# A change to a kernel

A Trainium2 kernel in Tile for eight cores. Each change is traced through the code before it is run; then its result is given, and at the end why.

## The inputs

From the reference program:

~~~python
D_MODEL = 2048
BATCH = 1
SEQ = 256
DEPTH = 1
N_META = 16
HEAD_DIM = 64
MIX_WIDTH = D_MODEL
RWKV_WIDTH = MIX_WIDTH // 2
SB_WIDTH = MIX_WIDTH - RWKV_WIDTH
RWKV_HEADS = RWKV_WIDTH // HEAD_DIM
SB_HEADS = SB_WIDTH // HEAD_DIM
DECAY_LORA = 64
ICLR_LORA = 64
GATE_LORA = 160
RWKV_COLS = 3 * RWKV_WIDTH + DECAY_LORA + ICLR_LORA + GATE_LORA
SB_COLS = 3 * SB_WIDTH
IN_COLS = RWKV_COLS + SB_COLS
D_FF = ((8 * D_MODEL // 3 + 255) // 256) * 256
CONV_WIDTH = 3
SB_BLOCK = 128
DEEPNORM_ALPHA = (2.0 * DEPTH) ** 0.25
DEEPNORM_BETA = (8.0 * DEPTH) ** -0.25
LN_EPS = 1e-5
GN_EPS = 64e-5
RMS_EPS = 1e-6
kernel_name = "hymba_rwkv7_stickbreak_deepnorm_convffn"
_first_inputs = setup_float32
_narrow_inputs = setup_float32
~~~

The reference program's inputs, by name, type and shape, before any split over the cores:

~~~text
x: bfloat16 [1, 256, 2048]
meta_tokens: bfloat16 [16, 2048]
emb_ln_g: bfloat16 [2048]
emb_ln_b: bfloat16 [2048]
w_in: bfloat16 [1, 2048, 6432]
rwkv_mu: bfloat16 [1, 3360]
rwkv_w0: bfloat16 [1, 1024]
rwkv_w2: bfloat16 [1, 64, 1024]
rwkv_a0: bfloat16 [1, 1024]
rwkv_a2: bfloat16 [1, 64, 1024]
rwkv_g2: bfloat16 [1, 160, 1024]
rwkv_k_k: bfloat16 [1, 1024]
rwkv_k_a: bfloat16 [1, 1024]
rwkv_r_k: bfloat16 [1, 16, 64]
rwkv_gn_g: bfloat16 [1, 1024]
rwkv_gn_b: bfloat16 [1, 1024]
sb_norm_g: bfloat16 [1, 1024]
w_out: bfloat16 [1, 2048, 2048]
ln1_g: bfloat16 [1, 2048]
ln1_b: bfloat16 [1, 2048]
ffn_w_up: bfloat16 [1, 2048, 11264]
ffn_conv_w: bfloat16 [1, 3, 5632]
ffn_conv_b: bfloat16 [1, 5632]
ffn_w_down: bfloat16 [1, 5632, 2048]
ln2_g: bfloat16 [1, 2048]
ln2_b: bfloat16 [1, 2048]
~~~

## The kernel

This version passes the check below. Parts that the changes do not touch are left out, as marked.

~~~python
import math
import ml_dtypes
import numpy as np
import concourse.bass as bass
import concourse.tile as tile
from concourse import mybir
AF = mybir.ActivationFunctionType
OP = mybir.AluOpType
BF = mybir.dt.bfloat16
F32 = mybir.dt.float32
GR = [list(range(8))]
T = 272
T0 = 14
N1 = T - T0
ALPHA = 2.0 ** 0.25
LAM = math.exp(-0.5)
CH = [(0, 96), (96, 192), (192, 272)]
D_FF = 5632
FF = 704
def input_shard_spec():
    A = ("core_a", "core_b", "hbm")
    return {
        "rwkv_w0": (None, A), "rwkv_a0": (None, A), "rwkv_k_k": (None, A), "rwkv_k_a": (None, A),
        "rwkv_gn_g": (None, A), "rwkv_gn_b": (None, A), "sb_norm_g": (None, A),
        "rwkv_w2": (None, None, A), "rwkv_a2": (None, None, A), "rwkv_g2": (None, None, A),
        "rwkv_r_k": (None, A, None), "w_out": (None, None, A),
        "ffn_conv_w": (None, None, A), "ffn_conv_b": (None, A), "ffn_w_down": (None, A, None),
    }
class _Consts:
    def __init__(self):
        self.cols, self.off, self.n = [], {}, 0
    def add(self, name, a):
        b = np.zeros((128, a.shape[1]), np.float32)
        b[: a.shape[0]] = a
        self.off[name] = (self.n, a.shape[1])
        self.cols.append(b)
        self.n += a.shape[1]
    def table(self):
        return np.concatenate(self.cols, axis=1)
def _consts():
    i = np.arange(128)
    c = _Consts()
    blk = (i[:, None] // 64 == i[None, :] // 64).astype(np.float32)
    c.add("blk", blk)
    c.add("cen", np.eye(128) - blk / 64)
    c.add("blk64", blk / 64)
    c.add("ntri", -(i[:, None] >= i[None, :]).astype(np.float32))
    c.add("nones", -np.ones((128, 128)))
    s = np.arange(96)
    su = (s[:, None] < s[None, :]).astype(np.float32)
    iu = (s[:, None] <= s[None, :]).astype(np.float32)
    off = lambda m: ((s[:, None] // (2 * m) == s[None, :] // (2 * m)) & (s[:, None] // m % 2 == 1) & (s[None, :] // m % 2 == 0)).astype(np.float32)
    c.add("m2", np.concatenate([-su, -off(1)], axis=1))
    c.add("m3", np.concatenate([iu, su, iu], axis=1))
    c.add("lv1t", off(1).T + np.eye(96))
    c.add("id4", np.concatenate([np.eye(96)] * 4, axis=1))
    for m in (2, 4, 8, 16, 32, 64):
        c.add("lv%d" % m, off(m) + np.eye(96))
    sel = np.zeros((128, 64))
    for p in range(128):
        for t in range(2):
            sel[p, t * 32 + 2 * (p % 16) + t] = -1
    c.add("sel", sel)
    f = _Consts()
    f.add("avg8", (i[:, None] // 8 == i[None, :] // 8) / 8.0)
    f.add("avg4", (i[:, None] % 32 == i[None, :] % 32) / 4.0)
    return c, f
HOP, SPAN = 0.18, 0.15
def _schedule(tasks, banks, start):
    names = list(tasks)
    users = {n: [] for n in names}
    readers = {}
    for n in names:
        for q in tasks[n]["needs"]:
            users[q].append(n)
        for x in tasks[n]["reads"]:
            readers.setdefault(x, set()).add(n)
    rank = {}
    def crit(n):
        if n not in rank:
            rank[n] = min(tasks[n]["cost"].values()) + tasks[n]["bias"] + max([crit(u) + HOP for u in users[n]], default=0.0)
        return rank[n]
    for n in names:
        crit(n)
    free, done, eng = dict(start), {}, {}
    slots = {t: [None] * k for t, k in banks.items()}
    nxt = {t: 0 for t in banks}
    order, left = [], set(names)
    def slot_free(tile):
        if tile is None:
            return 0.0
        r = readers[tile]
        return max(done[q] for q in r) + HOP if all(q in done for q in r) else None
    def place(n):
        t = tasks[n]
        if any(q not in done for q in t["needs"]):
            return None
        at, use, tags = t["at"], dict(nxt), []
        for x in t["opens"]:
            best = None
            for tag, k in banks.items():
                if use[tag] - nxt[tag] >= k:
                    continue
                f = slot_free(slots[tag][use[tag] % k])
                if f is not None and (best is None or f < best[0]):
                    best = (f, tag)
            if best is None:
                return None
            at = max(at, best[0])
            tags.append(best[1])
            use[best[1]] += 1
        opts = []
        for e, c in t["cost"].items():
            s = max([at, free.get(e, 0.0)] + [done[q] + (0.0 if eng[q] == e else HOP) for q in t["needs"]])
            opts.append((s + c, s, e))
        f, s, e = min(opts)
        return s, e, f, tags
    while left:
        cand = {}
        for n in sorted(left):
            p = place(n)
            if p:
                cand.setdefault(p[1], []).append((p[0], -rank[n], n, p))
        picks = []
        for e, l in cand.items():
            lo = min(l)[0]
            picks.append(min((x for x in l if x[0] <= lo + SPAN), key=lambda x: (x[1], x[0])))
        s, _, n, (s, e, f, tags) = min(picks)
        free[e], done[n], eng[n] = f, f, e
        for x, tag in zip(tasks[n]["opens"], tags):
            slots[tag][nxt[tag] % banks[tag]] = x
            nxt[tag] += 1
        left.remove(n)
        order.append((s, len(order), n, e, tags))
    return [(n, e, tags, s) for s, _, n, e, tags in sorted(order)]
def kernel(tc, ins, outs):
    _kernel(tc, ins, outs)
def _kernel(tc, ins, outs, dbg=None):
    nc = tc.nc
    V, S, G, P = nc.vector, nc.scalar, nc.gpsimd, nc.tensor
    out = outs[0]
    cb, cf = _consts()
    tab = nc.inline_tensor(cb.table().astype(ml_dtypes.bfloat16), name="ctab")
    tabf = nc.inline_tensor(cf.table().astype(np.float32), name="ftab")
    with tc.sbuf_pool(name="sb", bufs=1) as pool, tc.psum_pool(name="ps", bufs=1) as pp, tc.manual_schedule():
        def sb(name, shape, dt=BF, tag=None, bufs=None):
            if tag is None:
                return pool.tile(shape, dt, name=name)
            return pool.tile(shape, dt, name=name, tag=tag, bufs=bufs)
        def ps(shape=(128, 512), dt=F32, tag="ps"):
            return pp.tile(list(shape), dt, name=tag, tag=tag, bufs={"ps": 4, "pz": 2, "pj": 2}[tag])
        def dump(name, ap):
            if dbg is not None and name in dbg:
                nc.sync.dma_start(out=dbg[name][:], in_=ap)
        X01 = sb("X01", [128, 2, 2048], tag="xf", bufs=1)
        x0, x1 = X01[:, 0, :], X01[:, 1, :]
        nc.sync.dma_start(out=x0, in_=ins["x"][0, 0:128, :])
        nc.sync.dma_start(out=x1, in_=ins["x"][0, 128:256, :])
        xm = sb("xm", [128, 256])
        rA, rB, rC, rD = sb("rA", [32, 128]), sb("rB", [32, 128]), sb("rC", [64, 128]), sb("rD", [32, 128])
        nc.scalar.dma_start(out=xm[:], in_=ins["meta_tokens"][:, :].rearrange("t (c f) -> (t c) f", f=256))
        nc.scalar.dma_start(out=rA[0:16, :], in_=ins["emb_ln_g"][:].rearrange("(k p) -> k p", p=128))
        nc.scalar.dma_start(out=rA[16:32, :], in_=ins["emb_ln_b"][:].rearrange("(k p) -> k p", p=128))
        CF = sb("cf", [128, cf.n], F32)
        nc.sync.dma_start(out=CF[:], in_=tabf[:, :])
        pid = nc.sync.partition_id()
        pidv = nc.vector.partition_id()
        pidg = nc.gpsimd.partition_id()
        S.preload_act_table_set("natural_log_exp_and_others")
        w_in = ins["w_in"][0]
        wl = sb("wl", [128, 16, 288], tag="wl", bufs=1)
        nc.sync.dma_start(out=wl[:], in_=w_in[:, 3072:3360].rearrange("(k p) n -> p k n", p=128))
        W = {}
        Wall = sb("Wall", [128, 6, 16, 128], tag="big", bufs=1)
        CB = sb("cb", [128, cb.n])
        def loadw(n, o):
            W[n] = Wall[:, len(W)]
            nc.sync.dma_start(out=W[n], in_=w_in[:, bass.ds(pid * 128 + o, 128)].rearrange("(k p) n -> p k n", p=128))
        C = lambda n: CB[0:96 if n[0] in "ml" else 128, cb.off[n][0]: cb.off[n][0] + cb.off[n][1]]
        Cf = lambda n: CF[:, cf.off[n][0]: cf.off[n][0] + cf.off[n][1]]
        idt = sb("idt", [128, 128])
        ident = idt[:]
        G.memset(ident, 1.0)
        G.affine_select(ident, ident, [[1, 128]], OP.is_equal, 0.0, base=0, channel_multiplier=-1)
        V.memset(rB[:], 0.0)
        V.memset(rC[:], 0.0)
        V.memset(rD[:], 0.0)
        onef = sb("onef", [1, 1], F32)
        V.memset(onef[:], 1.0)
        eps = sb("eps", [128, 5], F32)
        V.memset(eps[:, 0:1], 1e-5)
        V.memset(eps[:, 1:2], 64e-5)
        V.memset(eps[:, 2:3], 1e-6)
        V.memset(eps[:, 4:5], 40.0)
        V.memset(eps[:, 3:4], 8 * math.log(2.0))
        mu = ins["rwkv_mu"]
        w2a2 = sb("w2a2", [128, 128])
        G.dma_start(out=rB[0:3, :], in_=mu[0, 0:3072].rearrange("(k c) -> k c", c=1024)[:, bass.ds(pidg * 128, 128)])
        G.dma_start(out=rB[3:5, :], in_=mu[0, 3072:3328].rearrange("(k p) -> k p", p=128))
        for r, n in ((5, "rwkv_w0"), (6, "rwkv_a0"), (7, "rwkv_k_k"), (8, "rwkv_k_a")):
            G.dma_start(out=rB[r:r + 1, :], in_=ins[n][0:1, :])
        G.dma_start(out=rB[9:10, 0:32], in_=mu[0:1, 3328:3360])
        G.dma_start(out=w2a2[0:64, :], in_=ins["rwkv_w2"][0])
        G.dma_start(out=w2a2[64:128, :], in_=ins["rwkv_a2"][0])
        nc.sync.dma_start(out=CB[:], in_=tab[:, :])
        G.memset(Wall[0:1, 0, 0, 0:1], 0.0)
        rows = [(rC[0:16, :], ins["ln1_g"][0, :].rearrange("(k p) -> k p", p=128)), (rC[16:32, :], ins["ln1_b"][0, :].rearrange("(k p) -> k p", p=128))]
# ... lines 208 to 211 left out
        rows.append((rC[55:56, 0:64], ins["ffn_conv_b"][0:1, 640:704]))
        rows.append((rC[56:58, :], ins["ln1_g"][0, bass.ds(pid * 256, 256)].rearrange("(k p) -> k p", p=128)))
        for n, o in (("k", 1024), ("r", 0), ("sq", 3360), ("sk", 4384), ("v", 2048), ("sv", 5408)):
            loadw(n, o)
# ... lines 216 to 228 left out
        def load_up():
            G.memset(wu[0:1, 0, 0:1], 0.0)
            G.memset(wu[0:1, 0, 768:769], 0.0)
            nc.sync.dma_start(out=wu[:, :, 0:704], in_=w_up[:, bass.ds(pid * FF, FF)].rearrange("(k p) n -> p k n", p=128))
            nc.sync.dma_start(out=wu[:, :, 768:1024], in_=w_up[:, bass.ds(pid * FF + D_FF, 256)].rearrange("(k p) n -> p k n", p=128))
        st = sb("st", [128, 9, 6], F32)
        mv = sb("mv", [128, 3, 2], F32)
        rstd = sb("rstd", [128, 3], F32)
        nmr = sb("nmr", [128, 3], F32)
        def rs_nm(i):
            S.activation(rstd[:, i:i + 1], mv[:, i, 1:2], AF.Ln, bias=eps[:, 0:1])
            S.activation(rstd[:, i:i + 1], rstd[:, i:i + 1], AF.Exp, scale=-0.5)
        def nrm(i, *aps):
            V.scalar_tensor_tensor(nmr[:, i:i + 1], mv[:, i, 0:1], -1.0, rstd[:, i:i + 1], OP.mult, OP.mult)
            for ap in aps:
                V.tensor_scalar(ap, ap, rstd[:, i:i + 1], nmr[:, i:i + 1], OP.mult, OP.add)
        hTf = sb("hT", [128, 16, T + 2], tag="hT", bufs=1)
        hT = hTf[:, :, 2:T + 2]
        TP = 288
# ... lines 248 to 297 left out
        KT = ((0, 3), (3, 6), (6, 9), (9, 13), (13, 16))
# ... lines 299 to 349 left out
        def allgather(dst, src, pat="R p f -> S p R f"):
            with tc.collective(replica_groups=GR, shared_outs=[dst], sems=1) as cc:
                (r,) = cc.sems
                inc = cc.remote_dma_broadcast_einops(dst, src, remote_sem=r, repeat=pat)
                cc.wait_inc(r, inc, acquire=[dst])
        def proj(a, w, lo, n, ks=range(16)):
            for k in ks:
                P.matmul(a[0:n, 0:T], lhsT=w[:, k, lo:lo + n], rhs=hT[:, k, :], start=k == 0, stop=k == 15)
            return a
        def mixa(t, a, i, n, eng):
            if eng == "act":
                S.activation(t[0:n, 0:T], a[0:n, 0:T], AF.Identity, scale=omm[0:n, i:i + 1])
            else:
                V.tensor_scalar(t[0:n, 0:T], a[0:n, 0:T], omm[0:n, i:i + 1], None, OP.mult)
        def mixb(t, a, i, n, o=None):
            o = t if o is None else o
            m = colB[0:n, i:i + 1] if i < 5 else colD[0:n, 4:5]
            V.scalar_tensor_tensor(o[0:n, 1:T], a[0:n, 0:T - 1], m, t[0:n, 1:T], OP.mult, OP.add)
# ... lines 368 to 372 left out
        VK = (0, 128, 144)
# ... lines 374 to 383 left out
        GN = ((128, 128), (256, 32))
# ... lines 385 to 416 left out
        E = sb("E", [128, 3, 97], F32)
# ... lines 418 to 431 left out
        KR = sb("KR", [128, 2, TP])
        BK = sb("BK", [128, 2, TP])
# ... lines 434 to 438 left out
        LG = sb("LG", [128, 8, 2, 34])
        LGf = LG[:].rearrange("p r a t -> p r (a t)")
        gate_cc = tc.collective(replica_groups=GR, shared_outs=[LGf], sems=1)
        gcc = gate_cc.__enter__()
        vm32 = sb("vm32", [128, T], F32)
# ... lines 444 to 446 left out
        HD = HS = (slice(0, 64), slice(64, 128))
        CS = [(0, 96), (96, 192), (192, 288)]
        LV = (2, 4, 8, 16, 32, 64)
        R3 = range(3)
        B, tasks, fns = {}, {}, {}
        def step(name, cost, needs, fn, opens=(), reads=(), at=0.0, bias=0.0):
            tasks[name] = dict(cost=cost, needs=needs.split(), at=at, opens=opens, reads=reads, bias=bias)
            fns[name] = fn
        PE, DV, AC, PO = (lambda c: {"P": c}), (lambda c: {"V": c}), (lambda c: {"S": c}), (lambda c: {"G": c})
        CP = lambda n: {"S": 0.09 + n / 1370, "V": 0.07 + n / 960}
        def copy(e, o, i):
            (S.copy if e == "S" else V.tensor_copy)(o, i)
        def proj4(key, w, j, rhs=None):
            proj(B[key], W[w], 0, 128, range(j, j + 4))
# ... lines 461 to 469 left out
        def vt_mm(e):
            for i in R3:
                P.matmul(B["vt"][:, 128 * i:128 * i + 128], lhsT=svT[:, VK[i]:VK[i] + 128], rhs=ident, start=True, stop=True)
        step("vtm", PE(0.2), "svT", vt_mm, opens=("vt",))
        step("vtc", CP(384), "vtm", lambda e: copy(e, vt[:].rearrange("p a b -> p (a b)"), B["vt"][:, 0:384]), reads=("vt",))
        def gg_mm(e):
            a = B["gg"]
            P.matmul(a[:, 0:T], lhsT=g2[:, 0, :], rhs=LG[:, :, 0, :], start=True, stop=False)
            P.matmul(a[:, 0:T], lhsT=g2[0:32, 1, :], rhs=LG[0:32, :, 1, :], start=False, stop=True)
        def g_send(e):
            inc = gcc.remote_dma_broadcast_einops(LGf, lgo[:].rearrange("p a t -> p (a t)"), remote_sem=gcc.sems[0], repeat="R p f -> S p R f")
            gcc.wait_inc(gcc.sems[0], inc, acquire=[LGf])
            gate_cc.__exit__(None, None, None)
            load_up()
# ... lines 484 to 490 left out
        def scores(a, d, st):
            P.matmul(a[:, 0:T], lhsT=kT[d, 0:128], rhs=qT[d, :], start=True, stop=False)
            P.matmul(a[:, T:T + 144], lhsT=kT[d, 128:256], rhs=qT[d, 128:T], start=False, stop=False)
            P.matmul(a[:, T + 144:W1], lhsT=kT[d, 144:272], rhs=qT[d, 256:T], start=False, stop=st)
        def mask(t):
            d = t[:, 0:2 * T].rearrange("p (a q) -> p a q", a=2)[:, :, 0:128]
            G.affine_select(d, d, [[0, 2], [1, 128]], OP.is_gt, 0.0, base=0, channel_multiplier=-1)
            l = t[:, T + 144:W1]
            G.affine_select(l, l, [[1, 16]], OP.is_gt, 0.0, base=112, channel_multiplier=-1)
            G.affine_select(l, l, [[0, 16]], OP.is_ge, 0.0, base=-112, channel_multiplier=1)
        def tri(h):
            a = B["z%d" % h]
            scores(a, HD[h], False)
            s1, s2 = s0[h][:, T:T + 144], s0[h][:, T + 144:W1]
            P.matmul(a[:, 0:T], lhsT=C("ntri"), rhs=s0[h][:, 0:T], start=False, stop=False)
            P.matmul(a[:, 128:T], lhsT=C("nones"), rhs=s1, start=False, stop=False)
            P.matmul(a[:, 256:T], lhsT=C("nones"), rhs=s2, start=False, stop=False)
            P.matmul(a[:, T:W1], lhsT=C("ntri"), rhs=s0[h][:, T:W1], start=False, stop=False)
            P.matmul(a[:, T + 128:T + 144], lhsT=C("nones"), rhs=s2, start=False, stop=True)
        def po_mm(h):
            d, po = HD[h], B["po"]
            P.matmul(po[d, 0:T], lhsT=vt[:, 0, d], rhs=A0[h][:, 0:T], start=True, stop=False)
            P.matmul(po[d, 128:T], lhsT=vt[:, 1, d], rhs=A0[h][:, T:T + 144], start=False, stop=False)
            P.matmul(po[d, 256:T], lhsT=vt[:, 2, d], rhs=A0[h][:, T + 144:W1], start=False, stop=True)
        for h in range(2):
            H = str(h)
# ... lines 517 to 520 left out
            step("smax" + H, DV(0.52), "aln" + H, lambda e, h=h: V.tensor_tensor(s0[h][:, 0:W1], B["c%d" % h][:, 0:W1], ee[h][:], OP.max), reads=("c" + H,))
            step("msk" + H, PO(0.85), "smax" + H, lambda e, h=h: mask(s0[h]))
            step("tri" + H, PE(0.75), "msk" + H, lambda e, h=h: tri(h), opens=("z" + H,))
            step("att" + H, AC(0.41), "tri" + H, lambda e, h=h: S.activation(A0[h][:, 0:W1], B["z%d" % h][:, 0:W1], AF.Exp), reads=("z" + H,))
            step("amk" + H, PO(0.85), "att" + H, lambda e, h=h: mask(A0[h]))
        step("po0", PE(0.33), "amk0 vtc", lambda e: po_mm(0), opens=("po",))
        step("po1", PE(0.33), "amk1 po0", lambda e: po_mm(1))
# ... lines 528 to 542 left out
        U = sb("U", [128, 8, 2, N1 + 2], tag="wl", bufs=1)
# ... lines 544 to 549 left out
        NX = [sb("nx%d" % c, [96, 2, 2, 96]) for c in R3]
        XT = [sb("xt%d" % c, [96, 2, 96])[:] for c in R3]
        XN = [NX[c][:, :, 1, :] for c in R3]
        GA = [sb("ga%d" % c, [96, 2, 3, 96]) for c in R3]
        TK = [sb("tk%d" % c, [96, 3 if c else 2, 128]) for c in R3]
        RH = [sb("rh%d" % c, [96, 128]) for c in R3]
        TV = sb("tv", [96, 3, 128])
        PB = {}
        def g1mm(c):
            a, b = CS[c]
            for h in range(2):
                d, pq = HS[h], B["g%d%d" % (c, h)]
                P.matmul(pq[0:96, 0:96], lhsT=BK[d, 0, a:b], rhs=KR[d, 0, a:b], start=True, stop=True)
                P.matmul(pq[0:96, 96:192], lhsT=KR[d, 0, a:b], rhs=BK[d, 0, a:b], start=True, stop=True)
        def g1id(c):
            nf = NX[c][:].rearrange("p h s t -> p (h s) t")
            if c == 0:
                V.tensor_tensor(nf, nf, C("id4")[0:96].rearrange("p (s t) -> p s t", s=4), OP.add)
            else:
                G.affine_select(nf, nf, [[0, 4], [1, 96]], OP.not_equal, 1.0, base=0, channel_multiplier=-1)
        def toks(c):
            a, b = CS[c]
            for i, x in enumerate((BK[:, 0, :], BK[:, 1, :], KR[:, 0, :])[:3 if c else 2]):
                P.matmul(B["tk%d" % c][0:96, 128 * i:128 * i + 128], lhsT=x[:, a:b], rhs=ident, start=True, stop=True)
        def tokv(e):
            for c, (a, b) in enumerate(CS):
                P.matmul(B["tv"][0:96, 128 * c:128 * c + 128], lhsT=vm[:, a:b], rhs=C("cen"), start=True, stop=True)
        def gram2(c):
            a, b = CS[c]
            for h in range(2):
                d, pq = HS[h], B["h%d%d" % (c, h)]
                P.matmul(pq[0:96, 0:96], lhsT=BK[d, 0, a:b], rhs=KR[d, 1, a:b], start=True, stop=True)
                P.matmul(pq[0:96, 96:288], lhsT=BK[d, 1, a:b], rhs=KR[d, :, a:b], start=True, stop=True)
        def pq_mm(c, li):
            for h in range(2):
                P.matmul(B["q%d" % c][0:96, h * 96:h * 96 + 96], lhsT=NX[c][:, h, 0, :], rhs=XN[c][:, h, :], start=True, stop=True)
        def pb_mask(c, li):
            PB[c] = sb("pb%d_%d" % (li, c), [96, 2, 96], BF, "pb%d" % c, 2)
            V.tensor_tensor(PB[c][:], B["q%d" % c][0:96, 0:192].rearrange("p (h t) -> p h t", h=2), C("lv%d" % LV[li]).unsqueeze(1).broadcast_to([96, 2, 96]), OP.mult)
        def pr_mm(c, li):
            pr, pb, x = B["r%d" % c], PB[c], XT[c]
            for h in range(2):
                if li < 5:
                    P.matmul(pr[0:96, h * 192:h * 192 + 96], lhsT=x[:, h, :], rhs=pb[:, h, :], start=True, stop=True)
                    P.matmul(pr[0:96, h * 192 + 96:h * 192 + 192], lhsT=pb[:, h, :], rhs=x[:, h, :], start=True, stop=True)
                else:
                    P.matmul(pr[0:96, h * 96:h * 96 + 96], lhsT=pb[:, h, :], rhs=x[:, h, :], start=True, stop=True)
        def lv_copy(e, c, li):
            pr = B["r%d" % c]
            if li < 5:
                x = sb("x%d_%d" % (li, c), [96, 2, 2, 96], BF, "xl%d" % c, 2)
                copy(e, x[:].rearrange("p h z t -> p (h z t)"), pr[0:96, 0:384])
                XN[c], XT[c] = x[:, :, 0, :], x[:, :, 1, :]
            else:
                x = sb("x%d_%d" % (li, c), [96, 2, 96])
                copy(e, x[:].rearrange("p h t -> p (h t)"), pr[0:96, 0:192])
                XT[c] = x[:]
        def rhv(c):
            for h, d in enumerate(HS):
                P.matmul(B["rh%d" % c][0:96, d], lhsT=GA[c][:, h, 1, :], rhs=TV[:, c, d], start=True, stop=True)
        step("tokv", PE(0.2), "vmB vm0", tokv, opens=("tv",))
        step("tv", CP(384), "tokv", lambda e: copy(e, TV[:].rearrange("p a b -> p (a b)"), B["tv"][0:96, 0:384]), reads=("tv",))
        for c in R3:
            D = str(c)
            step("g" + D, PE(0.2), "", lambda e, c=c: g1mm(c), opens=("g%d0" % c, "g%d1" % c))
            for h in range(2):
                step("gm%d%d" % (c, h), DV(0.27), "g" + D, lambda e, c=c, h=h: V.tensor_tensor(NX[c][:, h].rearrange("p s t -> p (s t)"), B["g%d%d" % (c, h)][0:96, 0:192], C("m2"), OP.mult), reads=("g%d%d" % (c, h),))
            step("id" + D, DV(0.27) if c == 0 else PO(0.47), "gm%d0 gm%d1" % (c, c), lambda e, c=c: g1id(c))
            step("xt" + D, DV(0.17), "id" + D, lambda e, c=c: V.tensor_tensor(XT[c], NX[c][:, :, 0, :], C("lv1t").unsqueeze(1).broadcast_to([96, 2, 96]), OP.mult))
            step("tok" + D, PE(0.2), "", lambda e, c=c: toks(c), opens=("tk" + D,))
            step("tk" + D, CP(384 if c else 256), "tok" + D, lambda e, c=c: copy(e, TK[c][:].rearrange("p a b -> p (a b)"), B["tk%d" % c][0:96, 0:384 if c else 256]), reads=("tk" + D,))
            step("gr" + D, PE(0.26), "KR1", lambda e, c=c: gram2(c), opens=("h%d0" % c, "h%d1" % c))
            for h in range(2):
                step("gn%d%d" % (c, h), DV(0.37), "gr" + D, lambda e, c=c, h=h: V.tensor_tensor(GA[c][:, h].rearrange("p s t -> p (s t)"), B["h%d%d" % (c, h)][0:96, 0:288], C("m3"), OP.mult), reads=("h%d%d" % (c, h),))
            step("rhv" + D, PE(0.07), "gn%d0 gn%d1 tv" % (c, c), lambda e, c=c: rhv(c), opens=("rh" + D,))
            step("rh" + D, CP(128), "rhv" + D, lambda e, c=c: copy(e, RH[c][:], B["rh%d" % c][0:96, 0:128]), reads=("rh" + D,))
            for li in range(6):
                L, prev = "%d%d" % (c, li), "ev%d%d" % (c, li - 1) if li else "xt" + D
                q, r = "q%s" % L, "r%s" % L
                step("pq" + L, PE(0.1), prev if li else "id" + D, lambda e, c=c, li=li, q=q: (B.__setitem__("q%d" % c, B[q]), pq_mm(c, li)), opens=(q,))
                step("pb" + L, DV(0.27), "pq" + L, lambda e, c=c, li=li: pb_mask(c, li), reads=(q,))
                step("pr" + L, PE(0.2 if li < 5 else 0.1), "pb%s %s" % (L, prev), lambda e, c=c, li=li, r=r: (B.__setitem__("r%d" % c, B[r]), pr_mm(c, li)), opens=(r,))
                step("ev" + L, CP(384 if li < 5 else 192), "pr" + L, lambda e, c=c, li=li: lv_copy(e, c, li), reads=(r,))
        bon = sb("bon", [128, T], F32)
        ysq = sb("ysq", [128, T])
        grs = sb("grs", [128, T], F32, "q2", 1)
        gt = sb("gt", [128, T], F32, "q3", 1)
        u = [sb("u%d" % c, [96, 128]) for c in R3]
        wt = [sb("wt%d" % c, [128, 96]) for c in R3]
        SS = [sb("S%d" % c, [128, 128]) for c in range(2)]
        def upre(c):
            for h, d in enumerate(HS):
                P.matmul(B["u%d" % c][0:96, d], lhsT=XT[c][:, h, :], rhs=RH[c][:, d], start=h == 0, stop=c == 0 and h == 1)
        def wmat(c):
            for h, d in enumerate(HS):
                P.matmul(B["w%d" % c][d, 0:96], lhsT=TK[c][:, 2, d], rhs=XT[c][:, h, :], start=True, stop=True)
        def ufin(e, c):
            if e == "S":
                S.mul(u[c][:], B["u%d" % c][0:96, 0:128], -1.0)
            else:
                V.tensor_scalar(u[c][:], B["u%d" % c][0:96, 0:128], -1.0, None, OP.mult)
        def spre(c):
            pS = B["S%d" % c]
            P.matmul(pS[:, 0:128], lhsT=TK[c][:, 1, :], rhs=TV[:, c, :], start=True, stop=False)
            if c:
                P.matmul(pS[:, 0:128], lhsT=ident, rhs=SS[c - 1][:], start=False, stop=False)
        def outs_(c):
            a, b = CS[c][0], min(CS[c][1], T)
            y = B["yB" if c == 2 else "yA"]
            for h, d in enumerate(HS):
                P.matmul(y[d, a:b], lhsT=TV[:, c, d], rhs=GA[c][:, h, 2, 0:b - a], start=True, stop=False)
                P.matmul(y[d, a:b], lhsT=u[c][:, d], rhs=GA[c][:, h, 0, 0:b - a], start=False, stop=c == 0)
            if c:
                P.matmul(y[:, a:b], lhsT=SS[c - 1][:], rhs=KR[:, 1, a:b], start=False, stop=True)
        for c in R3:
            D, Sp = str(c), "S%d" % (c - 1)
            step("up" + D, PE(0.17), "ev%d5 rh%d" % (c, c), lambda e, c=c: upre(c), opens=("u" + D,))
            if c:
                step("wm" + D, PE(0.16), "ev%d5 tk%d" % (c, c), lambda e, c=c: wmat(c), opens=("w" + D,))
                step("wt" + D, CP(96), "wm" + D, lambda e, c=c: copy(e, wt[c][:], B["w%d" % c][:, 0:96]), reads=("w" + D,))
                step("uS" + D, PE(0.07), "up%d wt%d %s" % (c, c, Sp), lambda e, c=c: P.matmul(B["u%d" % c][0:96, 0:128], lhsT=wt[c][:], rhs=SS[c - 1][:], start=False, stop=True))
            step("u" + D, {"S": 0.16, "V": 0.2}, ("uS" if c else "up") + D, lambda e, c=c: ufin(e, c), reads=("u" + D,))
            if c < 2:
                step("sp" + D, PE(0.13), "tk%d tv %s" % (c, Sp if c else ""), lambda e, c=c: spre(c), opens=("S" + D,))
                step("su" + D, PE(0.07), "sp%d u%d" % (c, c), lambda e, c=c: P.matmul(B["S%d" % c][:, 0:128], lhsT=TK[c][:, 0, :], rhs=u[c][:], start=False, stop=True))
                step("S" + D, DV(0.26), "su" + D, lambda e, c=c: V.scalar_tensor_tensor(SS[c][:], B["S%d" % c][:, 0:128], E[:, c, 96:97], C("blk"), OP.mult, OP.mult), reads=("S" + D,))
            step("out" + D, PE(0.36), "u%d gn%d0 gn%d1 tv KR1 %s" % (c, c, c, Sp if c else ""), lambda e, c=c: outs_(c), opens=() if c == 1 else ("yB" if c else "yA",))
        tasks["out1"]["needs"].append("out0")
        step("pbn", PE(0.14), "rk rkw", lambda e: P.matmul(B["bn"][:, 0:T], lhsT=rkw[:], rhs=rk[:], start=True, stop=True), opens=("bn",))
        step("bon0", DV(0.35), "pbn vmB vm0", lambda e: V.tensor_tensor(bon[:], B["bn"][:, 0:T], vm[:, 0:T], OP.mult), reads=("bn",))
        step("bon1", PO(0.93), "bon0 colD", lambda e: G.tensor_scalar(bon[:], bon[:], colD[:, 2:3], None, OP.add))
        step("bon2", PO(0.66), "bon1 ggc", lambda e: G.tensor_tensor(bon[:], bon[:], gg[:], OP.mult))
        for X, a, b, n in (("A", 0, 192, "out1"), ("B", 192, T, "out2")):
            y, w, lo = "y" + X, b - a, max(a, T0)
            sl, so = slice(a, b), slice(lo, b)
            step("ysq" + X, AC(0.07 + w / 1400), n, lambda e, y=y, sl=sl: S.activation(ysq[:, sl], B[y][:, sl], AF.Square), reads=(y,))
            step("gt" + X, DV(0.13 + w / 960), n + " ggc colD", lambda e, y=y, sl=sl: V.scalar_tensor_tensor(gt[:, sl], B[y][:, sl], colD[:, 1:2], gg[:, sl], OP.mult, OP.mult), reads=(y,))
            step("gpv" + X, PE(0.1), "ysq" + X, lambda e, X=X, sl=sl, w=w: P.matmul(B["gv" + X][:, 0:w], lhsT=C("blk64"), rhs=ysq[:, sl], start=True, stop=True), opens=("gv" + X,))
            step("gln" + X, AC(0.16 + w / 1400), "gpv" + X, lambda e, X=X, sl=sl, w=w: S.activation(grs[:, sl], B["gv" + X][:, 0:w], AF.Ln, bias=eps[:, 1:2]), reads=("gv" + X,))
            step("gex" + X, AC(0.11 + w / 1400), "gln" + X, lambda e, sl=sl: S.activation(grs[:, sl], grs[:, sl], AF.Exp, scale=-0.5))
            step("gy" + X, DV(0.05 + w / 960), "gt%s gex%s" % (X, X), lambda e, so=so: V.tensor_tensor(gt[:, so], gt[:, so], grs[:, so], OP.mult))
            step("yrw" + X, DV(0.05 + w / 960), "gy%s bon2" % X, lambda e, so=so, lo=lo, b=b: V.tensor_tensor(yrw[:, lo - T0:b - T0], gt[:, so], bon[:, so], OP.add))
        ES = sb("ES", [128, 2, 8, N1], tag="es", bufs=1)
        esb, erw = ES[:, 0], ES[:, 1]
        NA = 192 - T0
        e1_dst = [esb, erw[:, :, 0:NA], erw[:, :, NA:N1]]
        e1_cm = tc.collective(replica_groups=GR, shared_outs=e1_dst, sems=3)
        e1_open = []
        step("open", PO(0.1), "gsend", lambda e: e1_open.append(e1_cm.__enter__()), at=40.0, bias=10.0)
        PAT = "R p f -> S p R f"
        e1_src = [ysb[:], yrw[:, 0:NA], yrw[:, NA:N1]]
        e1_inc = {}
        ug = sb("ug", [128, 2, N1])
        def e1_send(i):
            e1_inc[i] = e1_open[0].remote_dma_broadcast_einops(e1_dst[i], e1_src[i], remote_sem=e1_open[0].sems[i], repeat=PAT)
        def wo_mm(m, ks, x, c0, c1, first=False, last=False):
            for k in ks:
                P.matmul(B["wa%d" % m][:, c0:c1], lhsT=wo[:, k, 128 * m:128 * m + 128], rhs=x[:, k % 8, c0:c1], start=first and k == ks[0], stop=last and k == ks[-1])
        for i, (src, wire) in enumerate((("ysb", 2.3), ("yrwA", 2.0), ("yrwB", 1.6))):
            step("send%d" % i, PO(0.06), "open %s%s" % (src, " send%d" % (i - 1) if i else ""), lambda e, i=i: e1_send(i))
            step("got%d" % i, {"N%d" % i: wire}, "send%d" % i, lambda e, i=i: e1_open[0].wait_inc(e1_open[0].sems[i], e1_inc[i], acquire=[e1_dst[i]]))
        for m in range(2):
            for h in range(2):
                step("wos%d%d" % (m, h), PE(0.5), "got0%s" % (" wos%d0" % m if h else ""), lambda e, m=m, h=h: wo_mm(m, range(8 + 4 * h, 12 + 4 * h), esb, 0, N1, first=h == 0), opens=() if h else ("wa%d" % m,))
            step("woA%d" % m, PE(0.6), "got1 wos%d1" % m, lambda e, m=m: wo_mm(m, range(8), erw, 0, NA))
            step("woB%d" % m, PE(0.35), "got2 woA%d" % m, lambda e, m=m: wo_mm(m, range(8), erw, NA, N1, last=True))
            step("ug%d" % m, DV(0.4), "woB%d hg%d" % (m, m), lambda e, m=m: V.scalar_tensor_tensor(ug[:, m, :], B["wa%d" % m][:, 0:N1], colC[:, 56 + m:57 + m], hg[:, m, :], OP.mult, OP.add), reads=("wa%d" % m,), bias=1.5 if m == 0 else 0.0)
        ND = 40
        def spin(e):
            P.matmul(B["dm"][:, 0:256], lhsT=ident, rhs=hTf[:].rearrange("p k t -> p (k t)")[:, 0:256], start=True, stop=True)
        for i in range(ND):
            step("dm%d" % i, PE(0.22), "dm%d" % (i - 1) if i else "", spin, opens=() if i else ("dm",), reads=("dm",) if i == ND - 1 else (), at=44.0, bias=-50.0)
        plan = _schedule(tasks, {"ps": 4, "pz": 2, "pj": 2}, {"P": 25.45, "S": 25.9, "V": 25.25, "G": 24.6})
        if dbg is not None and "plan" in dbg:
            dbg["plan"].extend(plan); raise RuntimeError("\n".join("%6.2f %s %s" % (q[3], q[1], q[0]) for q in plan))
        end = [t for n, _, _, t in plan if n == "woB0"][0]
        for name, e, tags, t_ in plan:
            if name[:2] == "dm" and t_ > end:
                continue
            for x, tag in zip(tasks[name]["opens"], tags):
                B[x] = ps(tag=tag)
            fns[name](e)
        e1_cm.__exit__(None, None, None)
        wa = [B["wa0"], B["wa1"]]
        def gather(pairs):
            with tc.collective(replica_groups=GR, shared_outs=[d for d, _, _ in pairs], sems=len(pairs)) as cc:
                incs = [cc.remote_dma_broadcast_einops(d, x, remote_sem=r, repeat=pat) for r, (d, x, pat) in zip(cc.sems, pairs)]
                for r, i, (d, _, _) in zip(cc.sems, incs, pairs):
                    cc.wait_inc(r, i, acquire=[d])
        ub, uq = sb("ub", [128, 2, N1]), sb("uq", [128, 2, N1])
        for m in range(2):
            V.scalar_tensor_tensor(ub[:, m, :], hown[:, m, :], ALPHA, wa[m][:, 0:N1], OP.mult, OP.add)
            S.activation(uq[:, m, :], ub[:, m, :], AF.Square)
        strow = sb("strow", [1, 2, 2 * N1])
        for i, t in enumerate((ub, uq)):
            a = ps()
            for m in range(2):
                P.matmul(a[0:1, 0:N1], lhsT=onesb[:, 0:1], rhs=t[:, m, :], start=m == 0, stop=m == 1)
            S.copy(strow[:, 0, i * N1:(i + 1) * N1], a[0:1, 0:N1])
            V.tensor_tensor(strow[:, 1, i * N1:(i + 1) * N1], a[0:1, 0:N1], strow[:, 0, i * N1:(i + 1) * N1], OP.subtract)
        wm = ps()
        for i in range(2):
            P.matmul(wm[:], lhsT=ident, rhs=hTf[:].rearrange("p k t -> p (k t)")[:, 0:512], start=True, stop=True)
        S8 = sb("S8", [8, 4 * N1])
        gather([(U[:, :, 0, 0:N1], ug[:, 0, :], PAT), (U[:, :, 1, 0:N1], ug[:, 1, :], PAT), (S8[:], strow[:].rearrange("p a f -> p (a f)"), "R p f -> S (R p) f")])
        G.memset(wu[0:1, 0, 1024:1025], 0.0)
        nc.sync.dma_start(out=wu[:, :, 1024:1408], in_=w_up[:, bass.ds(pid * FF + D_FF + 256, 384)].rearrange("(k p) n -> p k n", p=128))
        nc.sync.dma_start(out=wu[:, :, 704:768], in_=w_up[:, bass.ds(pid * FF + D_FF + 640, 64)].rearrange("(k p) n -> p k n", p=128))
        wd = sb("wd", [128, 6, 2048], tag="big", bufs=1)
        G.memset(wd[0:1, 0, 0:1], 0.0)
        nc.sync.dma_start(out=wd[:, 0:5, :], in_=ins["ffn_w_down"][0, 0:640, :].rearrange("(k p) n -> p k n", p=128))
        nc.sync.dma_start(out=wd[0:64, 5, :], in_=ins["ffn_w_down"][0, 640:704, :])
        bc = {}
        for n in ("ln1_g", "ln1_b", "ln2_g", "ln2_b"):
            bc[n] = sb("bc_" + n, [128, 512])
            for g in range(4):
                nc.sync.dma_start(out=bc[n][32 * g:32 * g + 32, :], in_=ins[n][0:1, 512 * g:512 * g + 512].broadcast_to([32, 512]))
        S8v = S8[:].rearrange("p (a i f) -> p a i f", a=2, i=2)
        mean, rs1, mr1 = sb("mean", [128, T], F32, "q5", 1)[:, 0:N1], sb("rs1", [128, T], F32, "q6", 1)[:, 0:N1], sb("mr1", [128, T], F32, "q7", 1)[:, 0:N1]
        def stats1():
            p1, p2 = ps(tag="pj"), ps(tag="pj")
            for i, p_ in enumerate((p1, p2)):
                for z in range(2):
                    P.matmul(p_[:, 0:N1], lhsT=onesb[0:8, :], rhs=S8v[:, z, i, :], start=z == 0, stop=z == 1)
            S.mul(mean[:], p1[:, 0:N1], 1.0 / 2048)
            S.activation(mr1[:], mean[:], AF.Square)
            V.scalar_tensor_tensor(rs1[:], p2[:, 0:N1], 1.0 / 2048, mr1[:], OP.mult, OP.subtract)
            V.tensor_scalar(rs1[:], rs1[:], 0.0, 1e-5, OP.max, OP.add)
            S.activation(rs1[:], rs1[:], AF.Ln)
            S.activation(rs1[:], rs1[:], AF.Exp, scale=-0.5)
            S.preload_act_table_set("silu_and_others")
            V.tensor_tensor(mr1[:], mean[:], rs1[:], OP.mult)
        res = sb("res", [128, 512], F32)
        uo = sb("uo", [128, 16, 32])
        ro = sb("ro", [1, 2, 4, 32], F32)
        def own():
            G.tensor_copy(uo[:], U[:].rearrange("p r m f -> p (r m) f")[:, :, bass.ds(pidg * 32 + 2, 32)])
            for g in range(4):
                G.tensor_copy(ro[:, 0, g, :], rs1[0:1, bass.ds(pidg * 32 + 2, 32)])
                G.tensor_copy(ro[:, 1, g, :], mr1[0:1, bass.ds(pidg * 32 + 2, 32)])
        def residual():
            pr = ps(tag="pz")
            for z in range(2):
                P.matmul(pr[:, z:z + 1], lhsT=ro[:, z].rearrange("p g t -> p (g t)"), rhs=onef[:], start=True, stop=True)
            rsc = sb("rsc", [128, 2], F32)
            V.tensor_copy(rsc[:, 0:1], pr[:, 0:1])
            V.tensor_scalar(rsc[:, 1:2], pr[:, 1:2], -ALPHA, None, OP.mult)
            pr = ps(tag="pz")
            for g in range(4):
                for j in range(4):
                    P.matmul(pr[32 * g:32 * g + 32, 128 * j:128 * j + 128], lhsT=uo[:, 4 * g + j, :], rhs=ident, start=True, stop=True)
            V.tensor_scalar(res[:], pr[:], rsc[:, 0:1], ALPHA, OP.mult, OP.mult)
            V.scalar_tensor_tensor(res[:], bc["ln1_g"][:], rsc[:, 1:2], res[:], OP.mult, OP.add)
            V.scalar_tensor_tensor(res[:], bc["ln1_b"][:], ALPHA, res[:], OP.mult, OP.add)
            dump("res", res[:])
        wsum = sb("wsum", [128, 6], F32)
        V.tensor_tensor(wsum[:], colC[:, 32:38], colC[:, 38:44], OP.add)
        V.tensor_tensor(wsum[:], wsum[:], colC[:, 44:50], OP.add)
        ncw = sb("ncw", [128, 18], F32)
        V.tensor_scalar(ncw[:], colC[:, 32:50], -1.0, None, OP.mult)
        cw = lambda i, t, n: ncw[0:n, 6 * i + t: 6 * i + t + 1]
        act = sb("act", [128, 6, 256])
        G.memset(act[64:128, 5, :], 0.0)
        G.memset(wd[64:128, 5, :], 0.0)
        Uk = U[:].rearrange("p r m f -> p (r m) f")
        rot = ["ps", "pz", "ps", "pj", "ps", "pz", "ps", "pj", "ps", "pz", "pj"]
        def up(t, v, a=None, o=(0, 1)):
            a = ps(tag=rot.pop(0)) if a is None else a
            for p_ in o:
                for k in range(p_, 16, 2):
                    w = wu[:, k, 128 * t + 768 * v:128 * t + 768 * v + 128]
                    P.matmul(a[:, 0:N1 + 2], lhsT=w, rhs=Uk[:, k, :], start=k == 0, stop=k == 15)
            return a
        TS = (0, 1, 2, 3, 4, 5)
        e0, e1_ = up(0, 0, o=(0,)), up(0, 1, o=(0,))
        up(0, 0, e0, (1,))
        stats1()
        up(0, 1, e1_, (1,))
        acc = {0: (e0, e1_)}
        pend = None
        def finish(t, n, vt_, sl_, pv_, vo):
            V.scalar_tensor_tensor(act[0:n, t, :], vt_, pv_[vo, N1 + 1:N1 + 2], sl_, OP.subtract, OP.mult)
        for t in TS:
            n = 64 if t == 5 else 128
            if t < 4:
                acc[t + 1] = (up(t + 1, 0), up(t + 1, 1))
            elif t == 4:
                acc[5] = (up(5, 0),) * 2
            pg_, pv_ = acc[t]
            gt_ = sb("gt%d" % t, [128, N1], F32, "fgt", 2)
            V.tensor_tensor(gt_[:], pg_[:, 0:N1], rs1[:], OP.mult)
            V.scalar_tensor_tensor(gt_[:], mr1[:], pg_[:, N1:N1 + 1], gt_[:], OP.mult, OP.subtract)
            sv_ = sb("sv%d" % t, [128, 256], F32, "fsv", 2)
            S.activation(sv_[0:n], gt_[0:n, 0:256], AF.Copy, scale=cw(0, t, n))
            cb_ = sb("cb%d" % t, [128, 1], F32)
            V.scalar_tensor_tensor(cb_[0:n], pg_[0:n, N1 + 1:N1 + 2], wsum[0:n, t:t + 1], colC[0:n, 50 + t:51 + t], OP.mult, OP.add)
            sl_ = sb("sl%d" % t, [128, 256], F32, "fsl", 2)
            if t == 5:
                vo, va, sa = slice(64, 128), gt_[64:128, 2:N1], sl_[64:128]
            else:
                vt_ = sb("vt%d" % t, [128, 256], F32, "fvt", 2)
                V.tensor_tensor(vt_[:], pv_[:, 2:N1], rs1[:, 2:N1], OP.mult)
                V.scalar_tensor_tensor(vt_[:], mr1[:, 2:N1], pv_[:, N1:N1 + 1], vt_[:], OP.mult, OP.subtract)
                vo, va, sa = slice(0, 128), vt_[:], sl_[:]
            if pend and t == 5:
                finish(*pend)
                pend = None
            V.scalar_tensor_tensor(sv_[0:n], gt_[0:n, 1:257], cw(1, t, n), sv_[0:n], OP.mult, OP.add)
            V.scalar_tensor_tensor(sv_[0:n], gt_[0:n, 2:258], cw(2, t, n), sv_[0:n], OP.mult, OP.add)
            S.activation(sa, sv_[0:n], AF.Silu, bias=cb_[0:n])
            if pend:
                finish(*pend)
            pend = (t, n, va, sa, pv_, vo)
        finish(*pend)
        dump("act", act[:])
        own()
        av = act[:].rearrange("p k (m t) -> p k t m", t=2)
        wv = wd[:].rearrange("p k (g j c) -> p k j g c", g=4, j=4)
        ss = sb("ss", [128, 512], F32)
        st2 = sb("st2", [128, 4, 6], F32)
        sel = C("sel").rearrange("p (t m) -> p t m", t=2)
        PA = sb("PA", [128, 4, 2, 512], tag="hT", bufs=1)
        RE = sb("RE", [128, 4, 2, 512], tag="es", bufs=1)
        KD = (0, 1, 2, 3, 4, 5)
        dn = {}
        def down(j, t, ks):
            if (j, t) not in dn:
                dn[j, t] = ps()
            for k in ks:
                P.matmul(dn[j, t][:], lhsT=av[:, k, t], rhs=wv[:, k, j], start=k == 0, stop=k == 5)
        def fold(j):
            rd = ps(tag="pz")
            for g in range(4):
                for t in range(2):
                    P.matmul(rd[32 * g:32 * g + 32, 0:128], lhsT=sel[:, t, :], rhs=RE[:, j, t, 128 * g:128 * g + 128], start=t == 0, stop=t == 1)
            V.tensor_tensor(ss[:, 128 * j:128 * j + 128], rd[:, 0:128], res[:, 128 * j:128 * j + 128], OP.add)
            V.bn_stats(st2[:, j, :], ss[:, 128 * j:128 * j + 128])
        for j in range(2):
            for t in range(2):
                down(j, t, KD[:4])
        for j in range(4):
            for t in range(2):
                down(j, t, KD[4:] if j < 2 else KD)
                if (j, t) == (3, 1):
                    S.copy(PA[:, j, t, 0:256], dn[j, t][:, 0:256])
                    V.tensor_copy(PA[:, j, t, 256:512], dn[j, t][:, 256:512])
                else:
                    (V.tensor_copy if t else S.copy)(PA[:, j, t, :], dn[j, t][:])
            if j == 0:
                residual()
        S.preload_act_table_set("natural_log_exp_and_others")
        with tc.collective(replica_groups=GR, shared_outs=[RE[:, j] for j in range(4)], sems=4) as cc:
            incs = [cc.remote_dma_broadcast_einops(RE[:, j], PA[:, j], remote_sem=cc.sems[j], rearrange="R (S i) t c -> S (R i) t c", sizes={"S": 8, "i": 16}) for j in range(4)]
            for j in range(4):
                cc.wait_inc(cc.sems[j], incs[j], acquire=[RE[:, j]])
        for j in range(4):
            fold(j)
        mv2 = sb("mv2", [128, 2], F32)
        V.bn_aggr(mv2[:], st2[:])
        V.scalar_tensor_tensor(mv2[:, 1:2], mv2[:, 0:1], mv2[:, 0:1], mv2[:, 1:2], OP.mult, OP.add)
        a = ps()
        P.matmul(a[:, 0:2], lhsT=Cf("avg4"), rhs=mv2[:], start=True, stop=True)
        f4 = sb("f4", [128, 4], F32)
        V.tensor_copy(f4[:, 0:2], a[:, 0:2])
        V.scalar_tensor_tensor(f4[:, 2:3], f4[:, 0:1], f4[:, 0:1], f4[:, 1:2], OP.mult, OP.subtract)
        V.tensor_scalar(f4[:, 2:3], f4[:, 2:3], -1.0, 0.0, OP.mult, OP.max)
        S.activation(f4[:, 3:4], f4[:, 2:3], AF.Ln, bias=eps[:, 0:1])
        S.activation(f4[:, 3:4], f4[:, 3:4], AF.Exp, scale=-0.5)
        yo = []
        FIN = sb("fin", [128, 2, 8, 256], tag="xf", bufs=1)
        fin = [FIN[:, i] for i in range(2)]
        for i in range(2):
            c_ = slice(256 * i, 256 * i + 256)
            yo.append(sb("yo%d" % i, [128, 256]))
            V.scalar_tensor_tensor(ss[:, c_], ss[:, c_], f4[:, 0:1], bc["ln2_g"][:, c_], OP.subtract, OP.mult)
            V.scalar_tensor_tensor(yo[i][:], ss[:, c_], f4[:, 3:4], bc["ln2_b"][:, c_], OP.mult, OP.add)
        with tc.collective(replica_groups=GR, shared_outs=fin, sems=2) as cc:
            incs = [cc.remote_dma_broadcast_einops(fin[i], yo[i][:], remote_sem=cc.sems[i], repeat=PAT) for i in range(2)]
            for i in range(2):
                cc.wait_inc(cc.sems[i], incs[i], acquire=[fin[i]])
        ov = out[0].rearrange("(r t) (g h c) -> h g t r c", r=8, g=4, h=2)
        for h in range(2):
            for g in range(4):
                (nc.sync if g % 2 else nc.scalar).dma_start(out=ov[h, g], in_=fin[h][32 * g:32 * g + 32, :, :])
~~~

## The check

Each version is built for the chip and then run in the instruction-level simulator with its race detector on. The run must end, and the outputs must be finite and agree with the reference within bounds. A version can fail by a data race, a semaphore race, a deadlock, NaN or inf, wrong values, a read of memory that it has not written, or a refusal by the build. The simulator fills memory that was never written with NaN and refuses most reads of bytes that still belong to an earlier tile. Tile gives a tile its slot at its first write; tiles of one tag take their slots in the order in which the code first writes them, while other ready work may be reordered; a deadlock over slots is found when the kernel is built.

## Change 1, to the kernel above

~~~diff
--- before.py
+++ after.py
@@ -4,6 +4,8 @@
 import concourse.bass as bass
 import concourse.tile as tile
 from concourse import mybir
+from concourse.libnrt import PhysicalAddress, logical_to_physical_core_id
+from concourse.replica_groups import get_dma_mask_from_physical
 AF = mybir.ActivationFunctionType
 OP = mybir.AluOpType
 BF = mybir.dt.bfloat16
@@ -924,9 +926,16 @@
             V.scalar_tensor_tensor(ss[:, c_], ss[:, c_], f4[:, 0:1], bc["ln2_g"][:, c_], OP.subtract, OP.mult)
             V.scalar_tensor_tensor(yo[i][:], ss[:, c_], f4[:, 3:4], bc["ln2_b"][:, c_], OP.mult, OP.add)
         with tc.collective(replica_groups=GR, shared_outs=fin, sems=2) as cc:
-            incs = [cc.remote_dma_broadcast_einops(fin[i], yo[i][:], remote_sem=cc.sems[i], repeat=PAT) for i in range(2)]
-            for i in range(2):
-                cc.wait_inc(cc.sems[i], incs[i], acquire=[fin[i]])
+            for arm in tc.SwitchCoreId([mybir.EngineType.Pool]):
+                rank, base, node = arm.logical % 8, arm.logical - arm.logical % 8, arm.node_id_4
+                phys = [logical_to_physical_core_id(base + r, node) for r in range(8)]
+                mask = [get_dma_mask_from_physical(p, phys[0]) for p in phys]
+                to = PhysicalAddress.from_phys(phys[0], node_id=node)
+                for i in range(2):
+                    cc.remote_dma(fin[i][:, rank, :], yo[i][:], remote_sem=cc.sems[i], pid=to.pnc, routing_id=to.rid, dma_engine_mask=mask[rank])
+                if rank == 0:
+                    for i in range(2):
+                        cc.wait_inc(cc.sems[i], sum(bin(m).count("1") for m in mask), acquire=[fin[i]])
         ov = out[0].rearrange("(r t) (g h c) -> h g t r c", r=8, g=4, h=2)
         for h in range(2):
             for g in range(4):
~~~

### Trace

1. Hunks in order.
 - Imports: adds `PhysicalAddress`, `logical_to_physical_core_id` and `get_dma_mask_from_physical`. These are build-time names and touch no memory.
 - Final collective: removes two `remote_dma_broadcast_einops(fin[i], yo[i][:], ...)` calls and two unconditional `wait_inc(..., acquire=[fin[i]])`. Adds a `tc.SwitchCoreId([mybir.EngineType.Pool])` loop with one arm per core. Each arm has two `cc.remote_dma` calls to `phys[0]`, and only the arm with `rank == 0` has the two waits. Touched: `FIN` (tag `xf`, `bufs=1`, `[128, 2, 8, 256]`), `yo0`, `yo1` and `cc.sems[0..1]`.
 - Unchanged below: eight `dma_start(out=ov[h, g], in_=fin[h][32 * g:32 * g + 32, :, :])`, outside the switch.

2. Names and shapes. `yo[i]` is `[128, 256]` bf16. `fin[i][:, rank, :]` with `fin[i] = FIN[:, i]` of shape `[128, 8, 256]` is `[128, 256]` bf16. Element counts and dtypes agree. For rank 0, i=0, the per-partition bytes are 0..511. For rank 3, i=0, they are 1536..2047. For rank 7, i=1, they start at 4096 + 3584 = 7680 and end at 8191. `FIN` has 2·8·256·2 = 8192 bytes per partition, so the last piece ends exactly at the end. Partition is dim 0 in every piece. No index leaves the tile.

3. Layout at the receiver. The old pattern is `PAT = "R p f -> S p R f"`, so sender R's block lands at `[p, R, f]`. The new destination puts sender `rank` at `[:, rank, :]`, which is the same place. The reader, `ov = out[0].rearrange("(r t) (g h c) -> h g t r c", ...)`, takes `fin[h][32g:32g+32, r, c]`, so r is still the sender. On rank 0 the arrangement closes as equal to the old one.

4. Do two senders collide on rank 0? The sixteen pieces are (i, rank) with i in 0..1 and rank in 0..7, at offsets 4096·i + 512·rank, all disjoint. `yo[i]` is written by the last `V.scalar_tensor_tensor` on VectorE before the collective and read by the sends. Tile orders that read through the tile's access history. There is no conflict between writers.

5. Semaphore arithmetic on rank 0. The wait value is `sum(bin(m).count("1") for m in mask)`, the engines of all eight senders' masks. Each sender issues one `remote_dma` per i, with `dma_engine_mask=mask[rank]` and `remote_sem=cc.sems[i]`. The Trainium skill page on DMA says each participating engine's last descriptor is a strongly ordered +1 that lands after that engine's data. If a masked remote DMA increments only through its masked engines, the sum over the eight senders is exactly the total, so the wait passes only when all pieces have landed. How many increments `remote_dma` itself makes lies inside the library, so this closes only on that reading. The sems for i=0 and i=1 are separate, so one piece cannot satisfy the other's wait.

6. Who receives on ranks 1 to 7? Take rank 3. Its arm computes `to = PhysicalAddress.from_phys(phys[0], node_id=node)`, so `to` is the physical core of logical `base + 0`. Both its sends go to core 0's `FIN`. No arm of any rank addresses `phys[1]` to `phys[7]`: the only destination in the loop is `to`, and it does not depend on `rank`. So core 3's own `FIN` gets zero bytes from the collective, its own block included, since the send of `yo[i]` from core 3 goes to core 0 as well. The same holds for cores 1, 2 and 4 to 7. Only core 0's self-send, rank 0, lands locally.

7. Do ranks 1 to 7 hang? Their arms contain no `wait_inc`. The removed waits would have hung there, since nothing increments those cores' `cc.sems`, but they were moved under `if rank == 0`. So these cores leave the switch after issuing their sends. There is no deadlock in the printed lines.

8. What follows on ranks 1 to 7? The output loop is not guarded by rank: `(nc.sync if g % 2 else nc.scalar).dma_start(out=ov[h, g], in_=fin[h][32 * g:32 * g + 32, :, :])`. For h=0, g=0 on core 3 the read covers partitions 0..31 and bytes 0..4095 of `FIN`. The middle trip h=0, g=3 covers partitions 96..127 of the same bytes. The last, h=1, g=3, covers bytes 4096..8191. All eight DMAs run on every core and read all 8192 bytes of all 128 partitions.

9. Who last wrote those bytes on core 3? `FIN = sb("fin", [128, 2, 8, 256], tag="xf", bufs=1)` shares its single slot with `X01 = sb("X01", [128, 2, 2048], tag="xf", bufs=1)`. `X01` is 2·2048·2 = 8192 bytes per partition, the same size. It was filled by `nc.sync.dma_start(out=x0, ...)` and `out=x1`. `nrm` can rewrite such rows in place, but those call sites are left out. No printed line between the two tiles writes the slot under another name. So on cores 1 to 7 the slot still holds what `X01` left. It is not fresh memory, so NaN fill is not what is met. They are an earlier tile's bytes, and `FIN` has had no write on that core.

10. Could `shared_outs=fin` count as a write there? It declares the buffers as targets, which lets Tile hand out the slot. It moves no data. The only thing that marked arrival was `wait_inc(..., acquire=[fin[i]])`, which ranks 1 to 7 no longer execute. So even though a dependency may be satisfied at build, the run on core 3 reads bytes that nothing put there under `FIN`. The check says the simulator refuses a read of bytes that still belong to an earlier tile.

11. Could the reads be harmless because only core 0's output counts? The lines shown say nothing about which core's `out` is compared. The passing code has every core gather and write the complete `out[0]`, which fits a copy per core. Even if only core 0's copy were compared, the DMAs still execute on cores 1 to 7, and the refusal in step 10 is raised at the read, not at the comparison. If the refusal did not come, cores 1 to 7 would store rows of `X01` in place of the result: finite and wrong.

12. Remaining places. `remote_dma` runs on the Pool queue, and `yo` and `fin` are both SBUF, so no PSUM operand reaches it. `arm.logical - arm.logical % 8` and `mask[rank]` stay in range for ranks 0..7. On rank 0 the reads are behind the two waits in its arm. Readiness of core 0's `FIN` before remote writes arrive is the collective's own business, and its lines are not printed. SBUF use does not grow.

13. Weighing. Core 0 should be correct, subject to the increment count of step 5. Cores 1 to 7 read a `FIN` that no DMA fills, in a slot last written as `X01`, on every schedule. The first failure expected is the simulator refusing that read at the output DMAs. Wrong values on those cores come second, and a pass would need both the stale reads and the other cores' outputs to go unchecked.

Verdict before the run: it reads memory that it has not written, or goes out of bounds (chance of passing: 17 in 100).

### Result

The version read memory that it had not written, or went out of bounds.

~~~text
concourse.bass_interp.WorkerFailure: Worker process crashed during simulation: 2 (exit code 1), 3 (exit code 1), 4 (exit code 1), 5 (exit code 1), 6 (exit code 1), 7 (exit code 1), 8 (exit code 1)
Worker 2 raised RuntimeError: Attempt to read data for sbuf tensor fin_1665 (id: 200) accessed memory that's potentially conflicting with
- X01_102 (line 151, id: 6)
(The other workers' errors are in this exception's `raised`, and on stderr.)
~~~

## Why change 1 failed

Another version passed the same check. Against the failing version:

~~~diff
--- before.py
+++ after.py
@@ -813,6 +813,8 @@
         act = sb("act", [128, 6, 256])
         G.memset(act[64:128, 5, :], 0.0)
         G.memset(wd[64:128, 5, :], 0.0)
+        FIN = sb("fin", [128, 2, 8, 256], tag="xf", bufs=1)
+        fin = [FIN[:, i] for i in range(2)]
         Uk = U[:].rearrange("p r m f -> p (r m) f")
         rot = ["ps", "pz", "ps", "pj", "ps", "pz", "ps", "pj", "ps", "pz", "pj"]
         def up(t, v, a=None, o=(0, 1)):
@@ -865,6 +867,7 @@
         finish(*pend)
         dump("act", act[:])
         own()
+        G.memset(FIN[:], 0.0)
         av = act[:].rearrange("p k (m t) -> p k t m", t=2)
         wv = wd[:].rearrange("p k (g j c) -> p k j g c", g=4, j=4)
         ss = sb("ss", [128, 512], F32)
@@ -918,8 +921,6 @@
         S.activation(f4[:, 3:4], f4[:, 2:3], AF.Ln, bias=eps[:, 0:1])
         S.activation(f4[:, 3:4], f4[:, 3:4], AF.Exp, scale=-0.5)
         yo = []
-        FIN = sb("fin", [128, 2, 8, 256], tag="xf", bufs=1)
-        fin = [FIN[:, i] for i in range(2)]
         for i in range(2):
             c_ = slice(256 * i, 256 * i + 256)
             yo.append(sb("yo%d" % i, [128, 256]))
~~~

The message names a read of `fin` in bytes still belonging to `X01`; that the simulator refuses such a read is the check's own rule. `FIN` and `X01` both use `tag="xf"`, `bufs=1`, at 8192 bytes per partition each. After the change every arm sends to `phys[0]` (`to` does not depend on `rank`), so on cores 1 to 7 no write fills `FIN`. Yet the output DMAs `in_=fin[h][32 * g:32 * g + 32, :, :]` stand after the switch on all cores. They do not hang: a dependent after the join waits for the largest count of the arms, and the join pads the other arms up to it. So they run and read bytes of `X01`. Seven workers, 2 to 8, crash; worker 1, likely core 0, does not.

The passing kernel's broadcast filled every core's `FIN`. The repair is `G.memset(FIN[:], 0.0)`, with the tile created earlier: all bytes now have a write under `FIN`. It silences the check: cores 1 to 7 now store zeros, and since that version passes, their copies of `out` are likely not compared.

On a chip (not run) the stale read itself would only store leftover `X01` rows in those copies. Core 0's result does not depend on them, so likely only the checker objects.

The trace in hindsight. The forecast was right, by the right cause: steps 6, 8 and 9 decided it (one destination, unguarded reads, a slot shared with `X01`).

Step 7 is right that the removed waits, kept on ranks 1 to 7, would have led to a hang, but not at the waits: as called here, `wait_inc` executes nothing, and the output DMAs would have waited for a count that no sender gives. Its "nothing increments those cores' `cc.sems`" is false of the changed code, where the join pads those counts. Step 10's "no longer execute" is false as worded: no rank ever executed `wait_inc`, and ranks 1 to 7 only stop announcing its count. Step 12's "behind the two waits in its arm" is right in effect but not in place: the reads themselves wait, after the join, for the largest count of the arms, which is the one that core 0 announced.

Byte ranges recount correctly. Step 5 rested on a guess about the library. Step 9's left-out lines are settled by the message naming `X01`. The second fault, wrong values on cores 1 to 7, remains in the passing version as zeros.

To carry over. When a broadcast to all cores becomes a send to one, check every unguarded read of the receive buffer on the other cores: a padded semaphore count lets it run, but on each core that runs it, the simulator refuses most such reads unless all bytes that it reads were last written under that tile's name.
